# A change to a kernel

A Trainium2 kernel in Tile. Each change is traced through the code before it is run; then its result is given, and at the end why.

## The inputs

From the reference program:

~~~python
D_MODEL = 1024
BATCH = 1
SEQ = 512
DEPTH = 2
N_MIXERS = 2
EXPAND = 2
D_INNER = EXPAND * D_MODEL
HEAD_SIZE = 64
N_HEADS = D_INNER // HEAD_SIZE
LORA_DECAY = 64
LORA_A = 64
LORA_V = 32
N_LERP = 6
CONV_WIDTH = 3
N_RWKV = (DEPTH + 1) // 2
N_CONV = DEPTH // 2
RMS_EPS = 1e-6
GN_EPS = 64e-5
L2_EPS = 1e-12
DEPTH_2 = 1
CHUNK = 64
CONV_DIM = D_MODEL // 2
CONV_WIDTH_2 = 31
N_HEADS_2 = 8
HEAD_DIM = 64
ATT_DIM = N_HEADS_2 * HEAD_DIM
QBLOCK = 128
D_FF = ((8 * D_MODEL + 3 * 256 - 1) // (3 * 256)) * 256
EPS = 1e-6
IN_COLS = 2 * CONV_DIM + 3 * ATT_DIM + 2 * D_MODEL
_drawn_inputs = setup_inputs
def setup_inputs(seed=0):
    out = dict(first_inputs(seed))
    for name, value in second_inputs(seed + 1).items():
        if name != "x":
            out[name + "_2"] = value
    return out
def setup_inputs(seed=0):
    import zlib
    import numpy as np
    out = dict(_drawn_inputs(seed))
    spreads = {}
    factors = {'a_w1': 3.381,
     'a_w2': 3.38,
     'a_lnw': 3.843,
     'a_lnb': 3.817,
     'conv_ln_b_2': 5.103,
     'b_conv_branch_2': 2.964,
     'b_norm': 3.903}
    for name, (base, spread) in spreads.items():
        noise = np.random.default_rng([zlib.crc32(name.encode()), seed]).standard_normal(out[name].shape)
        drawn = base * np.exp(spread * noise) if base else spread * noise
        out[name] = __import__('jax').numpy.asarray(drawn.astype(out[name].dtype))
    for name, factor in factors.items():
        out[name] = (out[name] * factor).astype(out[name].dtype)
    return out
~~~

## The kernel

This version passes the check below. Parts that the changes do not touch are left out, as marked.

~~~python
from contextlib import ExitStack
from functools import partial
import concourse.bass as bass
import concourse.tile as tile
from concourse import mybir
from concourse._compat import with_exitstack
F32 = mybir.dt.float32
F32R = mybir.dt.float32r
I32 = mybir.dt.int32
AF = mybir.ActivationFunctionType
ALU = mybir.AluOpType
AX = mybir.AxisListType
PSUM = bass.MemoryType.PSUM
DRAM = bass.MemoryType.DRAM
P = 128
T = 512
NT = T // P
D = 1024
KD = D // P
DI = 2048
KI = DI // P
C = 64
NC = T // C
# ... lines 24 to 30 left out
class Products:
    def __init__(self, nc, wraw, whl, wx, psum, engines, count=0, run=1):
        self.nc, self.wraw, self.whl, self.wx, self.psum, self.engines = nc, wraw, whl, wx, psum, engines
# ... lines 34 to 36 left out
    def fetch(self, src, nk, nf, twice=False, pool=None):
        nc = self.nc
        i = self.count = self.count + 1
        raw = self.wx.tile([P, 1024], F32, tag="wr", name="wr", bufs=1) if i % 3 == 2 else \
            self.wraw.tile([P, 1024], F32, tag="wr", name="wr")
        src = src.rearrange("(k p) f -> p k f", p=P)
# ... lines 43 to 49 left out
    def high(self, raw, nk, n, pool):
        hi = pool.tile([P, 1024], F32R, tag="wh", name="wh")
        copy = self.nc.scalar.copy(out=hi[:, :n], in_=raw[:, :n])
# ... lines 53 to 56 left out
        lo = pool.tile([P, 1024], F32R, tag="wl", name="wl")
        for eng, sl in zip(self.engines, (slice(0, n // 2), slice(n // 2, n))):
            eng.tensor_tensor(out=lo[:, sl], in0=raw[:, sl], in1=hi[:, sl].bitcast(F32), op=ALU.subtract)
        return tuple(z[:, :n].rearrange("p (k f) -> p k f", k=nk) for z in (hi, lo))
    def load_chunk(self, src, nk, nf, twice=False, pool=None):
        f = self.fetch(src, nk, nf, twice, pool)
        return self.low(self.high(*f), *f)
    def dense_feat(self, ps, src, x, nk):
        nc = self.nc
        xh, xl = x
        wh, wl = self.load_chunk(src, nk, P)
# ... lines 68 to 72 left out
    def feat_group(self, ws, x, late=()):
        nc = self.nc
        xh, xl = x
        late = list(late)
        pss = [self.bank() for _ in ws]
        for half in range(2):
            sl = slice(half * 256, half * 256 + 256)
# ... lines 80 to 87 left out
    def dense_tok(self, pss, src, x, nk, done, tail=1, ahead=(), prep=None):
# ... lines 89 to 92 left out
        def mm(w, c, k, t):
            wh, wl = w
# ... lines 95 to 118 left out
    def out_proj(self, src, x, nk, first, finish, ahead=(), tail=3, prep=None):
# ... lines 120 to 125 left out
def two_block_kernel(ctx, tc, A, out):
# ... lines 127 to 133 left out
    wraw = ctx.enter_context(tc.tile_pool(name="wraw", bufs=2))
    whl = ctx.enter_context(tc.tile_pool(name="whl", bufs=2))
    small = ctx.enter_context(tc.tile_pool(name="small", bufs=2))
    dram = ctx.enter_context(tc.tile_pool(name="dram", bufs=1, space=DRAM))
# ... lines 138 to 140 left out
    def slot(i, dt=F32R, name=None):
        return rc.tile([P, KD, T], dt, tag=f"s{i}", name=name or f"s{i}")
    def split(hi, lo, src):
        copy = nc.scalar.copy(out=hi, in_=src)
# ... lines 145 to 181 left out
    def pack(name, items, pool, psum, prev=None):
        raw = pool.tile([P, P], F32, tag="pk", name=name + "_raw", bufs=4)
# ... lines 184 to 188 left out
        for key in items:
# ... lines 190 to 197 left out
        for key, o in offs.items():
# ... lines 199 to 209 left out
    kbD, zrD, nD = ([dram.tile([P, w], F32, tag=f"{n}{j}", name=f"{n}{j}") for j in range(KI)]
                    for n, w in (("kbD", 1024), ("zrD", 1024), ("nD", T)))
    with ExitStack() as rk_ctx:
# ... lines 213 to 232 left out
        kz = rk_ctx.enter_context(tc.tile_pool(name="kz", bufs=1))
        for name, shape in (("sums", [P, KI // 2, 2, NC, 2]), ("pcl", [P, KI // 2, 2, NC])):
            sconst[name] = kz.tile(shape, F32, tag=name, name=name)
        iv = rk_ctx.enter_context(tc.tile_pool(name="iv", bufs=1))
        shared = dict(xg=[], VU=[], y2=[])
# ... lines 238 to 241 left out
def pre_phase(nc, tc, A, E):
    pack, col, cols, slot, power, hid = (E[k] for k in ("pack", "col", "cols", "slot", "power", "hid"))
    wraw, whl, small, ident, ones, x_v = (E[k] for k in ("wraw", "whl", "small", "ident", "ones", "x_v"))
# ... lines 245 to 251 left out
    with ExitStack() as s:
        hp = s.enter_context(tc.tile_pool(name="hp", bufs=1))
        wx = s.enter_context(tc.tile_pool(name="wx0", bufs=2))
# ... lines 255 to 263 left out
        def lerp(out, idx, k, sl=slice(0, T)):
# ... lines 265 to 399 left out
        class Hidden:
# ... lines 401 to 404 left out
            def step(self, k):
                wh, wl = self.w
# ... lines 407 to 461 left out
        for i, (key, m, a) in enumerate((("a_w0", 0.5, None), ("a_a0", 0.5, None), ("a_ka", 0.5, None),
                                         ("a_ka", -0.5, 1.0))):
# ... lines 464 to 467 left out
        for b in range(0, P, 32):
            src = ident[b:b + 32, b:b + 32].rearrange("p (c u g) -> p c u g", u=1, g=4)
            nc.gpsimd.tensor_copy(out=turned[b:b + 32].rearrange("p c (u g) -> p c u g", g=4),
                                  in_=src.to_broadcast([32, 8, 8, 4]))
        nc.vector.transpose(out=xone, in_=turned)
        ahead["w"] = M.load_chunk(A["a_w_in"][0, 1][:, 0:P], KD, P, pool=whl)
# ... lines 474 to 478 left out
HEADS = (slice(0, 64), slice(64, 128))
# ... lines 480 to 483 left out
class Ops(list):
    def op(self, eng, cost, fn, pri, key, deps=(), use=(), new=(), dma=0.0, mode=None):
        self.append(dict(eng=eng, cost=cost, fn=fn, pri=pri, key=key, deps=deps, use=use, new=new, dma=dma, mode=mode,
                         j=key[0]))
def emit_ops(nc, tc, ops, bufs):
    ET = mybir.EngineType
    order = list_schedule(ops, bufs)
    with tc.manual_schedule(engines={ET.PE, ET.DVE, ET.Activation, ET.Pool, ET.SP}):
        for o in order:
            o["fn"]()
INVERSE = dict(Nq=2, dn=1, X32=1, xtmp=1, Xd=1, X64=2, XT=1, FT=1)
def inverse(nc, E, L, q, pm, deps=()):
    iv, nD, shared = E["iv"], E["nD"], E["shared"]
    rmask, xone = (E["sconst"][k] for k in ("rmask", "xone"))
    S = shared[q] = {}
    op, pri = L.op, 20 if q == 0 else q - 0.5
    def K(*a):
        return (q,) + a
    if "FT" not in shared:
        shared["FT"] = iv.tile([P, 17, 32], F32, tag="FT", name="FT")
        nc.gpsimd.memset(shared["FT"], 0.0)
    FT = shared["FT"]
    def ld_n():
# ... lines 507 to 513 stand in the diff
            nc.scalar.copy(out=N[:, :, 0:32], in_=N[:, :, 32:64])
        return go
    def dn(p):
        def go():
            if p == 0:
                S["dn"] = iv.tile([P, 2, 32, 32], F32, tag="dn", name="dn")
            src = S["N"][:, p].rearrange("p hd cp c -> p c (hd cp)")[:, 0:32, :]
            nc.vector.transpose(out=S["dn"][:, p].rearrange("p i (u g) -> p i u g", g=4),
                                in_=src.rearrange("p c (u o) -> p c u o", o=1).to_broadcast([P, 32, 8, 4]))
        return go
    def x32():
        S["X32"] = iv.tile([P, 2, 8, 32], F32, tag="X32", name="X32")
        nc.scalar.copy(out=S["X32"].rearrange("p j c r -> p j (c r)"),
# ... lines 527 to 530 left out
    def x_mul(i):
        def go():
            if i == 31:
                S["xtmp"] = iv.tile([P, 2, 80], F32, tag="xtmp", name="xtmp")
            w, c = 8 - i // 4, i // 4
            nc.vector.tensor_tensor(out=tmp(i),
                                    in0=S["dn"][:, :, i:i + 1, 0:i].to_broadcast([P, 2, w, i]),
                                    in1=S["X32"][:, :, c:, i:i + 1].to_broadcast([P, 2, w, i]), op=ALU.mult)
        return go
    def x_sub(i):
        def go():
            X = S["X32"][:, :, i // 4:, 0:i]
            nc.vector.tensor_tensor(out=X, in0=X, in1=tmp(i), op=ALU.subtract)
        return go
    for h in range(2):
        op("ACT", 0.6, n_diag(h), pri + 0.1, K("n_diag", h), [K("ld_n")], ["Nq"])
    for p in range(2):
        op("DVE", 1.15, dn(p), pri + 0.1, K("dn", p), [K("n_diag", 0), K("n_diag", 1)],
           ["Nq"] + (["dn"] if p else []), [] if p else ["dn"])
    op("ACT", 0.6, x32, pri, K("x32"), [], [], ["X32"])
    prev = [K("dn", 0), K("dn", 1), K("x32")]
    for i in range(31, 0, -1):
        cst = 0.08 + 2 * i * (8 - i // 4) / 960
        op("DVE", cst, x_mul(i), pri + 0.1, K("x_mul", i), prev,
# ... lines 555 to 558 left out
        def go():
            if p == 0:
                S["Xd"] = iv.tile([P, 2, 8, 32], F32, tag="Xd", name="Xd")
            nc.vector.transpose(out=S["Xd"][:, p].rearrange("p u (c g) -> p c u g", g=4),
                                in_=S["X32"][:, p].rearrange("p c (u g) -> p c u g", g=4))
        return go
    def place(b):
        def go():
            if b == 0:
                S["X64"] = iv.tile([P, 16, C], F32, tag="X64", name="X64", bufs=2)
                S["X"] = S["X64"].rearrange("p (j hd cp) c -> p j hd cp c", j=2, hd=2)
            nc.scalar.activation(out=S["X64"][:, :, 32 * b:32 * b + 32],
                                 in_=S["Xd"].rearrange("p j u c -> p (j u) c"), func=AF.Copy,
                                 scale=rmask[:, b:b + 1])
# ... lines 573 to 583 left out
    def ft_mm():
        N = S["N"].rearrange("p j hd cp c -> p (j hd cp) c")
# ... lines 586 to 591 left out
    def h_out(h):
        def go():
            r = slice(64 * h, 64 * h + 32)
            nc.scalar.activation(out=S["X64"][r, :, 32:64], in_=S["ps_h"][r], func=AF.Copy, scale=-1.0)
        return go
    for p in range(2):
        op("DVE", 0.43, xd(p), pri + 0.1, K("xd", p), prev, ["X32"] + (["Xd"] if p else []), [] if p else ["Xd"])
    for b in range(2):
        op("ACT", 0.6, place(b), pri + 0.1, K("place", b), [K("xd", 0), K("xd", 1)],
           ["Xd"] + (["X64"] if b else []), [] if b else ["X64"])
    op("DVE", 0.69, xt, pri + 0.1, K("xt"), [K("place", 0)], ["X64"], ["XT"])
    op("PE", 0.9, ft_mm, pri + 0.1, K("ft_mm"), [K("xt")], ["Nq", "XT"], ["m"], mode="q")
    op("ACT", 0.6, ft, pri + 0.1, K("ft"), [K("ft_mm")], [("m", "ft_mm")], ["FT"])
    op("PE", 0.9, h_mm, pri + 0.1, K("h_mm"), [K("ft"), K("place", 1)], ["FT", "X64"], ["m"], mode="q")
    for h in range(2):
        op("ACT", 0.6, h_out(h), pri + 0.1, K("h_out", h), [K("h_mm")], [("m", "h_mm"), "X64"])
# ... lines 608 to 614 left out
def gate_input(nc, L, E, key, deps, pri):
    rc, xgD, xg = E["rc"], E["xgD"], E["shared"]["xg"]
    def ld_xg(k):
        def go():
            if k == 0:
                xg.append(rc.tile([P, KD, T], F32R, tag="s2", name="xg_hi"))
                xg.append(rc.tile([P, KD, T], F32R, tag="s3", name="xg_lo"))
            nc.sync.dma_start(out=xg[1][:, k, :].bitcast(F32), in_=xgD[:, k, :])
        return go
    def xg_hi(k):
        def go():
            nc.scalar.copy(out=xg[0][:, k, :], in_=xg[1][:, k, :].bitcast(F32))
        return go
    def xg_lo(k):
        def go():
            nc.vector.tensor_tensor(out=xg[1][:, k, :], in0=xg[1][:, k, :].bitcast(F32),
                                    in1=xg[0][:, k, :].bitcast(F32), op=ALU.subtract)
        return go
    for k in range(KD):
# ... lines 634 to 644 stand in the diff
        def go():
            E["shared"]["VU"].append(iv.tile([P, NC, 2, C], F32, tag=f"VU{p}", name=f"VU{p}"))
            clear_own(nc, E["shared"]["VU"][p], p)
        return go
    def ld_v(p):
        def go():
            v_rows(nc, E["vD"], E["shared"]["VU"][p], p)
        return go
# ... lines 653 to 662 stand in the diff
    gmask = E["sconst"]["gmask"]
    reset, hind, rkind, half, sums, pcl = (E["sconst"][k] for k in ("reset", "hind", "rkind", "half", "sums", "pcl"))
    l2 = E["low_rank"]
    L = Ops()
    op = L.op
    with ExitStack() as s:
        sc = s.enter_context(tc.tile_pool(name="sc1", bufs=1))
        pl = s.enter_context(tc.tile_pool(name="pl", bufs=2, space=PSUM))
        pk = s.enter_context(tc.tile_pool(name="pk", bufs=2, space=PSUM))
        pn = s.enter_context(tc.tile_pool(name="pn", bufs=1, space=PSUM))
        pm = s.enter_context(tc.tile_pool(name="pm1", bufs=1, space=PSUM))
        bufs1 = dict(sg=2, dec=2, inv=1, tha=1, kmod=2, kap=1, ksq=1, kap_p=1, rkp=1, rt=2, N=2)
        def st(shape, name):
            return sc.tile(shape, F32, tag=name, name=name, bufs=bufs1[name])
        def chunks(t):
            return t.rearrange("p (c s) -> p c s", s=C)
        def build(j):
            S = {}
            f0, q, p = j * P, j // 2, j % 2
            mine, other = (slice(0, 4, 3), slice(1, 3)) if p == 0 else (slice(1, 3), slice(0, 4, 3))
            if j == 0:
                S.update(E["ahead"])
            def K(*a):
                return (j,) + a
# ... lines 687 to 690 left out
            for eng, cost, step, pri, key, deps, use, new in (
                    ("SP", 0.3, "load", j - 1.4, K("ld_l2"), [], [], ["l2r"]),
                    ("ACT", 0.31, "high", j - 0.5, K("l2h"), [K("ld_l2")], ["l2r"], ["l2h"]),
                    ("DVE", 0.33, "low", j - 0.5, K("l2l"), [K("l2h")], ["l2r", "l2h"], ["l2l"])):
                op(eng, cost if j else 0.0, partial(l2[step], S, j) if j else (lambda: None), pri, key, deps, use, new,
                   dma=0.7 if j else 0.0)
            def lora(i, x):
                def go():
                    ps = pl.tile([P, T], F32, tag="l", name=f"ps_l{i}")
                    nc.tensor.matmul(ps, S["lh"][:, i, :], x, start=True, stop=False)
                    nc.tensor.matmul(ps, l2lo[:, i, :], x, start=False, stop=True)
                    S[f"l{i}"] = chunks(ps)
                return go
            for i, x in enumerate((hidw, hida)):
                op("PE", 0.46, lora(i, x), j - 0.1 + 0.02 * i, K("lora", i), [K("l2l")], ["l2h", "l2l"], ["l"],
                   mode="w")
# ... lines 707 to 742 left out
            def ld_w(which):
                def go():
                    raw = S["raw", which] = wraw.tile([P, 1024], F32, tag="wr", name="wr")
                    nc.sync.dma_start(out=raw.rearrange("p (k f) -> p k f", k=KD),
                                      in_=A["a_w_in"][0, which][:, f0:f0 + P].rearrange("(k p) f -> p k f", p=P))
                return go
            def w_hi(which):
                def go():
                    S["wh", which] = whl.tile([P, 1024], F32R, tag="wh", name="wh")
                    nc.scalar.copy(out=S["wh", which], in_=S["raw", which])
                return go
            def w_lo(which, hf):
                def go():
                    if hf == 0:
                        S["wl", which] = whl.tile([P, 1024], F32R, tag="wl", name="wl")
                    sl = slice(T * hf, T * hf + T)
                    nc.vector.tensor_tensor(out=S["wl", which][:, sl], in0=S["raw", which][:, sl],
                                            in1=S["wh", which][:, sl].bitcast(F32), op=ALU.subtract)
                return go
            def dense(which, x, k):
                def go():
                    if k == 0:
                        S["ps", which] = pk.tile([P, T], F32, tag="k", name=f"ps_d{which}")
                    wh, wl = (S[n, which].rearrange("p (k f) -> p k f", k=KD) for n in ("wh", "wl"))
# ... lines 767 to 771 left out
            for o, which, x in ((0, 1, xk), (1, 0, xr)):
                p0 = j + 0.5 * o
                early = j == 0 and which == 1
                if early:
                    S["wh", 1], S["wl", 1] = (z.rearrange("p k f -> p (k f)") for z in E["ahead"]["w"])
                def go(f):
                    return (lambda: None) if early else f
                op("SP", 0.0 if early else 0.2, go(ld_w(which)), p0 - 1.3, K("ld_w", which), new=["wr"],
                   dma=0.0 if early else 2.5)
                op("ACT", 0.0 if early else 1.04, go(w_hi(which)), p0 - 0.3, K("w_hi", which), [K("ld_w", which)],
                   [("wr", "ld_w", which)], ["wh"])
                for hf in range(2):
                    op("DVE", 0.0 if early else 0.69, go(w_lo(which, hf)), p0 - 0.25, K("w_lo", which, hf),
                       [K("w_hi", which)] + ([K("w_lo", which, 0)] if hf else []),
                       [("wr", "ld_w", which), ("wh", "w_hi", which)] + ([("wl", "w_lo", which, 0)] if hf else []),
                       [] if hf else ["wl"])
                for k in range(KD):
                    n = KD * o + k
                    op("PE", 0.69, dense(which, x, k), p0 + k / 16, K("dense", n),
                       [K("w_lo", which, k // 4), K("lora", 1)] + ([K("dense", n - 1)] if n else []),
                       [("wh", "w_hi", which), ("wl", "w_lo", which, 0)] + ([("k", "dense", KD * o)] if k else []),
                       ["k"] if k == 0 else [], mode="w")
# ... lines 794 to 797 left out
            def kap():
                S["kap"] = st([P, NC, C], "kap")
                nc.scalar.activation(out=S["kap"], in_=kv(), func=AF.Copy, scale=col("a_kk", j))
            op("ACT", 0.57, kap, j + 0.45, K("kap"), [K("dense", 7)], [("k", "dense", 0)], ["kap"])
            def kmod():
                nc.vector.tensor_tensor(out=S["kmod"], in0=S["kmod"], in1=kv(), op=ALU.mult)
            op("DVE", 0.69, kmod, j + 0.45, K("kmod"), [K("dense", 7), K("kmod0")], [("k", "dense", 0), "kmod"])
            def ksq():
                S["ksq"] = st([P, NC, C], "ksq")
                nc.scalar.activation(out=S["ksq"], in_=S["kap"], func=AF.Square)
            op("ACT", 0.52, ksq, j + 0.48, K("ksq"), [K("kap")], ["kap"], ["ksq"])
            def kap_p():
                S["kap_p"] = st([P, NC, C], "kap_p")
                nc.vector.scalar_tensor_tensor(out=S["kap_p"], in0=S["tha"], scalar=1.0, in1=S["kap"], op0=ALU.add,
                                               op1=ALU.mult)
            op("DVE", 0.69, kap_p, j + 0.48, K("kap_p"), [K("kap"), K("tha")], ["kap", "tha"], ["kap_p"])
            def kb_b():
                nc.vector.tensor_tensor(out=blocks(S["KB"], mine), in0=pairs(S["kap_p"]), in1=pairs(S["inv"]),
                                        op=ALU.mult)
            op("DVE", 0.69, kb_b, j + 0.55, K("kb_b"), [K("kap_p"), K("inv"), K("kb_k")], ["inv", "kap_p", "KB"])
            def kb_k():
                S["KB"] = kz.tile([P, 1024], F32, tag="KB", name="KB", bufs=2)
                nc.vector.tensor_tensor(out=blocks(S["KB"], other), in0=pairs(S["kmod"]), in1=pairs(S["inv"]),
# ... lines 821 to 827 stand in the diff
            def zr_r():
                nc.vector.tensor_tensor(out=blocks(S["ZR"], other), in0=pairs(rv()), in1=pairs(S["dec"][:, :, 1:]),
                                        op=ALU.mult)
            op("DVE", 0.69, zr_r, j + 0.96, K("zr_r"), [K("dense", 15), K("zr_z")], [("k", "dense", 8), "dec", "ZR"])
            def rkp():
                S["rkp"] = st([P, NC, C], "rkp")
                nc.vector.tensor_tensor(out=S["rkp"], in0=rv(), in1=S["kmod"], op=ALU.mult)
            op("DVE", 0.69, rkp, j + 0.98, K("rkp"), [K("dense", 15), K("kmod")], [("k", "dense", 8), "kmod"], ["rkp"])
            def n_mm():
                ps = S["ps_n"] = pn.tile([P, 2, NC, C], F32, tag="n", name="ps_n")
                kb, zr = (S[n].rearrange("p (c s f) -> p c s f", c=NC, s=2) for n in ("KB", "ZR"))
                for c in range(NC):
# ... lines 840 to 843 left out
            op("PE", 0.45, n_mm, j + 1.3, K("n_mm"), [K("kb_b"), K("zr_z")], ["KB", "ZR"], ["n"], mode="q")
# ... lines 845 to 849 left out
            op("DVE", 0.69, n_mask, j + 1.3, K("n_mask"), [K("n_mm")], ["n"], ["N"])
# ... lines 851 to 853 left out
            op("DVE", 0.69, n_scale, j + 1.4, K("n_scale"), [K("n_mask"), K("sums")], ["N", "rt"])
            def store(src, dst):
                def go():
                    t = S[src]
                    nc.sync.dma_start(out=dst[j], in_=t if src != "N" else t.rearrange("p hd cp f -> p (hd cp f)"))
                return go
            op("SP", 0.2, store("KB", kbD), j + 0.9, K("st_kb"), [K("kb_b")], ["KB"], dma=2.5)
            op("SP", 0.2, store("ZR", zrD), j + 1.2, K("st_zr"), [K("zr_r")], ["ZR"], dma=2.5)
            op("SP", 0.2, store("N", nD), j + 1.5, K("st_n"), [K("n_scale")], ["N"], dma=1.3)
            def sums_mm():
                ps = S["ps_s"] = pn.tile([P, 2, NC, 2], F32, tag="s", name="ps_s")
                for c in range(NC):
# ... lines 866 to 870 left out
            op("PE", 1.0, sums_mm, j + 1.31, K("sums_mm"), [K("ksq"), K("rkp")], ["ksq", "rkp"], ["s"], mode="h")
# ... lines 872 to 874 left out
                                        op1=ALU.mult)
                nc.vector.reciprocal(out=rt, in_=rt)
                for h in range(2):
                    c0 = (h + p) % 2
                    nc.vector.tensor_copy(out=sums[HEADS[h], q, 1, 1 - c0::2, :], in_=S["ps_s"][HEADS[h], 1, 1 - c0::2, :])
                    nc.vector.tensor_copy(out=sums[HEADS[h], q, 0, c0::2, :], in_=rt[HEADS[h]])
            op("DVE", 1.0, sums_out, j + 1.35, K("sums"), [K("sums_mm")], ["s"], ["rt"])
# ... lines 882 to 889 stand in the diff
    gmask, sums, pcl = (E["sconst"][k] for k in ("gmask", "sums", "pcl"))
    L = Ops()
    op = L.op
    Q = KI // 2
    with ExitStack() as s:
        sc = s.enter_context(tc.tile_pool(name="sc2", bufs=1))
        pd = s.enter_context(tc.tile_pool(name="pd", bufs=1, space=PSUM))
        pm = s.enter_context(tc.tile_pool(name="pm", bufs=3, space=PSUM))
        pc = s.enter_context(tc.tile_pool(name="pc", bufs=1, space=PSUM))
        def st(shape, name, bufs=1, dt=F32):
            return sc.tile(shape, dt, tag=name, name=name, bufs=bufs)
        gs = [rc.tile([P, KD, T], F32, tag=f"s{b}", name=f"g{b}").rearrange("p k f -> p (k f)") for b in range(2)]
        Vs = E["shared"]["VU"] + [st([P, NC, 2, C], f"VU{b}") for b in (2, 3)]
# ... lines 903 to 906 left out
        def build(q):
            if q:
                inverse(nc, E, L, q, pm)
            S = E["shared"][q]
            def K(*a):
                return (q,) + a
            def G(p):
# ... lines 914 to 922 stand in the diff
                return t.rearrange("p (c s f) -> p c s f", c=NC, s=2)
            def ld_v(p):
                def go():
                    S["VU", p] = Vs[(2 * q + p) % 4]
                    v_rows(nc, vD, S["VU", p], 2 * q + p)
                return go
            def ld_vn():
                S["V"] = st([P, NC, 2, C], "V")
                for p in range(2):
                    v_rows(nc, vD, S["V"], 2 * q + p)
            loaded = q == 0
# ... lines 934 to 943 stand in the diff
                def go():
                    ps = [pm.tile([P, 4, 2, C], F32, tag="m", name=f"ps_g{hd}") for hd in range(2)]
                    S["gps", p, b] = ps
                    kb, zr = chunked(S["KB", p]), chunked(S["ZR", p])
                    for c in range(4 * b, 4 * b + 4):
                        for slot in range(2):
                            for hd in range(2):
# ... lines 951 to 954 left out
                def go():
                    m = gmask[:, 2 * C * p:2 * C * p + 4 * C]
                    nc.vector.tensor_tensor(
                        out=G(p)[:, hd, 4 * b:4 * b + 4, :, :].rearrange("p (a b) s f -> p a (b s f)", b=2),
                        in0=S["gps", p, b][hd].rearrange("p (a b) s f -> p a (b s f)", b=2), in1=over(m, 2),
                        op=ALU.mult)
                return go
            def kbt(p, b):
                def go():
                    ps = S["ps_t", p, b] = pm.tile([P, 4, P], F32, tag="m", name="ps_t")
                    for i in range(4):
                        nc.tensor.transpose(ps[:, i, :], chunked(S["KB", p])[:, 4 * b + i, :, :], ident)
                return go
            def kbt_out(p, b):
                def go():
                    if b == 0:
                        S["KBT", p] = st([P, NC, P], "KBT", 4)
                    nc.scalar.copy(out=S["KBT", p][:, 4 * b:4 * b + 4, :], in_=S["ps_t", p, b])
                return go
# ... lines 974 to 980 stand in the diff
                           [K("gram", p, b)], [("m", "gram", p, b), ("G", "gram", p, 0)])
            for p in range(2):
                for b in range(2):
                    op("PE", 0.44, kbt(p, b), q + 0.5, K("kbt", p, b), [K("gram", p, 1)], [] if loaded else [("KB", "ld_kb", p)],
                       ["m"] + ([] if b else ["KBT"]), mode="w")
                    op("ACT", 0.59, kbt_out(p, b), q + 0.5, K("KBT", p, b), [K("kbt", p, b)],
                       [("m", "kbt", p, b), ("KBT", "kbt", p, 0)])
# ... lines 988 to 1004 left out
            def z_state(c, y):
                def go():
                    for hd, p, u, v in each(c):
                        i, pa = (1 - own(p, c), v) if y else (own(p, c), u)
                        mm(wy(pa, hd, c, y), chunked(S["ZR", p])[HEADS[hd], c, i, :], S["St", c - 1][HEADS[hd], p, :])
                return go
            def wn(c):
                def go():
                    S["Wn"] = st([P, 2, C], "Wn", 2)
                    nc.scalar.activation(out=S["Wn"], in_=S["WY"][:, :, 2 * (c % 4), :], func=AF.Copy, scale=-1.0)
# ... lines 1015 to 1027 left out
                def go():
                    if c == NC - 1:
                        S["us"] = pc.tile([P, 2, 8, C], F32, tag="us", name="us")
                    for hd, p, u, v in each(c):
                        mm(S["us"][u, 0, hd, :], S["X"][u, p, hd, c // 2, :], S["Wn"][u, hd, :], c == NC - 1 and hd == 0)
                return go
            def u_out(c):
                def go():
                    S["U"] = st([P, 2, C], "UU", 2)
                    rn = sums[:, q, 0, c, :].rearrange("p (hd o) -> p hd o", o=1).to_broadcast([P, 2, C])
                    nc.vector.tensor_tensor(out=S["U"], in0=S["us"][:, 0, 0:2, :], in1=rn, op=ALU.mult)
                return go
            def s_add(c):
                def go():
                    for hd, p, u, v in each(c):
                        mm(S["us"][HEADS[hd], p, 2, :], S["KBT", p][u, c, HEADS[hd]], S["U"][u, hd, :])
                return go
            def s_new(c):
                def go():
                    S["St", c] = st([P, 2, C], "St", 2)
                    nc.vector.tensor_tensor(out=S["St", c], in0=S["us"][:, :, 2, :],
                                            in1=pcl[:, q, :, c:c + 1].to_broadcast([P, 2, C]), op=ALU.mult)
                return go
            def y_add(c):
                def go():
                    for hd, p, u, v in each(c):
                        mm(wy(v, hd, c, 1), G(p)[u, hd, c, 1 - own(p, c), :], S["U"][u, hd, :])
                return go
            def y_out(b):
                def go():
                    if b == 0:
                        S["Y"] = st([P, NC, 2, C], "Y", 2)
                    nc.scalar.copy(out=S["Y"][:, 4 * b:4 * b + 4, :, :].rearrange("p c hd f -> p hd c f"),
                                   in_=S["WY"][:, :, 1::2, :])
                return go
            zs = [] if loaded else [("ZR", "ld_zr", p) for p in range(2)]
# ... lines 1064 to 1066 left out
            for c in range(NC):
# ... lines 1068 to 1072 left out
                late = c in (0, 1, 2, 4, 5)
# ... lines 1074 to 1086 left out
                op("PE", 0.26, u_mm(c), e, K("u", c),
# ... lines 1088 to 1090 left out
                   mode="q")
# ... lines 1092 to 1103 left out
                def go():
                    if b == 0:
                        S["mu"], S["var"], S["r"] = (st([P, 2, 8], n, 2) for n in ("mu", "var", "r"))
                    mu = S["mu"][:, b, :]
                    nc.vector.tensor_reduce(out=mu, in_=heads_of("Y", b), axis=AX.X, op=ALU.add)
                    nc.vector.tensor_scalar(out=mu, in0=mu, scalar1=-1.0 / 64, scalar2=None, op0=ALU.mult)
# ... lines 1110 to 1113 left out
                def go():
                    scr = st([P, C], "scr")
                    nc.scalar.activation(out=scr, in_=heads_of("Y", b)[:, u, :], func=AF.Square,
                                         bias=S["mu"][:, b, u:u + 1], accum_out=S["var"][:, b, u:u + 1])
                return go
            def gn(b):
                def go():
                    v, r, mu = (S[n][:, b, :] for n in ("var", "r", "mu"))
                    nc.gpsimd.tensor_scalar(out=v, in0=v, scalar1=1.0 / 64, scalar2=64e-5, op0=ALU.mult, op1=ALU.add)
                    nc.gpsimd.tensor_tensor(out=r, in0=v, in1=mhalf[:, 0:1].to_broadcast([P, 8]), op=ALU.pow)
                    nc.gpsimd.tensor_tensor(out=mu, in0=mu, in1=r, op=ALU.mult)
                return go
            def scale(b, u):
                def go():
                    y = heads_of("Y", b)[:, u, :]
                    nc.scalar.activation(out=y, in_=y, func=AF.Identity, scale=S["r"][:, b, u:u + 1],
                                         bias=S["mu"][:, b, u:u + 1])
                return go
            def bonus(b):
                def go():
                    v = heads_of("V", b)
                    rk = sums[:, q, 1, 4 * b:4 * b + 4, :].rearrange("p c (hd o) -> p (c hd) o", o=1)
                    nc.vector.tensor_tensor(out=v, in0=v, in1=rk.to_broadcast([P, 8, C]), op=ALU.mult)
                return go
            def turn(b):
                def go():
                    for n in "VY":
                        ps = S["t" + n, b] = pm.tile([P, T], F32, tag="m", name="t" + n)
                        for i in range(4):
                            nc.tensor.transpose(ps[:, i * P:(i + 1) * P], S[n][:, 4 * b + i, :, :], ident)
# ... lines 1144 to 1149 left out
                def go():
                    if (p, b) == (0, 0):
                        S["yo"] = st([P, 2, T], "yo")
                    j = 2 * q + p
                    nc.scalar.activation(out=rows_of(p, b), in_=mine(S["tY", b], p), func=AF.Identity,
                                         scale=col("a_lnw", j), bias=col("a_lnb", j))
                return go
            def total(p, b):
                def go():
                    nc.vector.tensor_tensor(out=rows_of(p, b), in0=mine(S["tV", b], p), in1=rows_of(p, b), op=ALU.add)
                return go
            def y_store(p):
                def go():
                    nc.sync.dma_start(out=yD[(2 * q + p) * P:(2 * q + p + 1) * P, :], in_=S["yo"][:, p, :])
                return go
            e = q + 1.8
            for b in range(2):
                op("DVE", 0.9, mean(b), e, K("mean", b), [K("y_out", b)], ["Y"] + (["mu"] if b else []),
# ... lines 1168 to 1175 left out
                op("DVE", 0.69, bonus(b), e, K("bonus", b), [K("ld_vn")], ["V"])
                op("PE", 0.88, turn(b), e, K("turn", b), [K("bonus", b), K("scale", b, 7)], ["V", "Y"], ["m", "m"],
                   mode="w")
                for p in range(2):
                    f = (p, b) == (0, 0)
                    op("ACT", 0.36, affine(p, b), e, K("affine", p, b), [K("turn", b)] + ([] if f else [K("affine", 0, 0)]),
                       [("m", "turn", b)] + ([] if f else ["yo"]), ["yo"] if f else [])
                    op("DVE", 0.45, total(p, b), e, K("total", p, b), [K("affine", p, b)],
                       [("m", "turn", b), "yo"])
            for p in range(2):
                op("SP", 0.2, y_store(p), e, K("y_store", p), [K("total", p, 0), K("total", p, 1)], ["yo"], dma=1.0)
# ... lines 1187 to 1210 stand in the diff
                            S["ps"] = pd.tile([P, T], F32, tag="d", name="ps_g")
                        wh, wl = (S[n].rearrange("p (k f) -> p k f", k=KD) for n in ("wh", "wl"))
                        nc.tensor.matmul(S["ps"], wh[:, k, :], xg[0][:, k, :], start=k == 0, stop=False)
                        nc.tensor.matmul(S["ps"], wh[:, k, :], xg[1][:, k, :], start=False, stop=False)
                        nc.tensor.matmul(S["ps"], wl[:, k, :], xg[0][:, k, :], start=False, stop=k == KD - 1)
                    return go
                def silu():
                    S["sg"] = st([P, T], "sgt", 2)
                    nc.scalar.activation(out=S["sg"], in_=S["ps"], func=AF.Silu)
# ... lines 1220 to 1236 stand in the diff
                tile_ops(i)
        def first_rows():
            S, made = {}, E["shared"]["y2"]
            def ld(i):
                def go():
                    if i == 0:
                        S["in"] = rc.tile([P, KD, T], F32, tag="s0", name="y_in")
                    for b, src in enumerate((yD, sgD)):
                        nc.sync.dma_start(out=S["in"][:, 2 * i + b, :], in_=src[i * P:(i + 1) * P, :])
                return go
            def gated(i):
                def go():
                    y = S["in"][:, 2 * i, :]
                    nc.vector.tensor_tensor(out=y, in0=y, in1=S["in"][:, 2 * i + 1, :], op=ALU.mult)
                return go
            def high(i):
                def go():
                    if i == 0:
                        for b in range(2):
                            made.append(rc.tile([P, KD, T], F32R, tag=f"s{2 + b}", name=f"y_hl{b}"))
                    nc.scalar.copy(out=made[0][:, i, :], in_=S["in"][:, 2 * i, :])
                return go
            def low(i):
                def go():
                    nc.vector.tensor_tensor(out=made[1][:, i, :], in0=S["in"][:, 2 * i, :],
                                            in1=made[0][:, i, :].bitcast(F32), op=ALU.subtract)
                return go
            for i in range(4):
                op("SP", 0.4, ld(i), 40 + i, ("y", "ld", i), [(Q - 2, "y_add", NC - 1)] + ([("y", "ld", 0)] if i else []),
                   dma=2.0)
                op("DVE", 0.69, gated(i), 40 + i, ("y", "gated", i), [("y", "ld", i)])
                op("ACT", 0.6, high(i), 40 + i, ("y", "high", i),
                   [("y", "gated", i), (100 + KI - 1, "dense", 7)] + ([("y", "high", 0)] if i else []))
                op("DVE", 0.69, low(i), 40 + i, ("y", "low", i), [("y", "high", i)])
        for q in range(Q):
# ... lines 1272 to 1274 left out
        emit_ops(nc, tc, L, dict(KB=2, ZR=4, V=1, VU=4, m=3, G=4, KBT=4, wy=1, UU=2, **INVERSE,
                                 Wn=2, us=1, St=2, Y=2, mu=2, yo=1, wr=2, wh=2, wl=2, d=1, sgt=2))
# ... lines 1277 to 1281 left out
def list_schedule(ops, bufs):
# ... lines 1283 to 1317 left out
    end, rings, done_use, order, mode, held, pipe = {}, {}, {}, [], None, set(), 0.0
# ... lines 1319 to 1334 left out
    while True:
# ... lines 1336 to 1340 left out
        held, best = set(), None
# ... lines 1342 to 1372 left out
        if e == "PE":
            if o["mode"] != mode:
                cost += SWITCH
            mode = o["mode"]
# ... lines 1377 to 1399 left out
def post_phase(ctx, tc, A, out, E):
    nc = tc.nc
    col, ident, ones, split, slot = (E[k] for k in ("col", "ident", "ones", "split", "slot"))
    wraw, whl, x_v, after, yD, sgD = (E[k] for k in ("wraw", "whl", "x_v", "after", "yD", "sgD"))
# ... lines 1404 to 1407 left out
    small = ctx.enter_context(tc.tile_pool(name="small2", bufs=2))
    wx = ctx.enter_context(tc.tile_pool(name="wx", bufs=2))
# ... lines 1410 to 1413 left out
    def gain_tile(pool, key, load=True):
# ... lines 1415 to 1450 left out
    def residual_norm(pool, gain, hl, late):
# ... lines 1452 to 1458 left out
        def first(t, ps):
# ... lines 1460 to 1467 left out
    def two_norms(pool, gain, gain2, hl, late):
        s1, s2 = ([sums(n) for _ in range(NT)] for n in ("ss", "ss2"))
        xg = [None] * NT
        def half(t, ps, f):
            sl = slice(f * T, (f + 1) * T)
# ... lines 1473 to 1478 left out
        def first(t, ps):
# ... lines 1480 to 1501 left out
    def post_norm(pool, gain, done):
        ss = [sums("ss") for _ in range(NT)]
        gm = [None] * NT
        def half(t, ps, f):
            sl = slice(f * T, (f + 1) * T)
# ... lines 1507 to 1510 left out
        def first(t, ps):
# ... lines 1512 to 1517 left out
    with ExitStack() as s:
# ... lines 1519 to 1538 left out
        late = []
# ... lines 1540 to 1542 left out
    with ExitStack() as s:
        cp = s.enter_context(tc.tile_pool(name="cp", bufs=1))
# ... lines 1545 to 1547 left out
        with tc.tile_pool(name="cq", bufs=1) as cq:
# ... lines 1549 to 1571 left out
        def src(i):
            return w[:, i * P:(i + 1) * P]
        late = []
        ws = out_proj(A["b_w_out"][0], y2, KI, *two_norms(ep, gain, gain2, hl1, late), [src(i) for i in (4, 0, 5, 1)])
        late = [late[i] for i in (2, 4, 0, 1, 3, 5)]
# ... lines 1577 to 1581 left out
    with ExitStack() as s:
        mp = s.enter_context(tc.tile_pool(name="mp", bufs=1))
        conv = mp.tile([P, 4, T], F32, tag="conv", name="conv")
        at = tuple(mp.tile([P, 4, T], F32R, tag=f"at{i}", name=f"at{i}") for i in range(2))
# ... lines 1586 to 1588 left out
        with tc.tile_pool(name="mq", bufs=1) as mq:
# ... lines 1590 to 1670 left out
("ggg,cg,c", "c,cg,g", "c,cg,g", ",ng,g", "a,g,g", ",g,bbg", ",g,bbb", ",g,bbb")]
            attention(nc, tc, locals() | E)
        with tc.tile_pool(name="mr", bufs=1) as mq:
# ... lines 1674 to 1687 left out
    with ExitStack() as s:
        ep = s.enter_context(tc.tile_pool(name="ep3", bufs=1))
        gpost, gnext = gain_tile(ep, "norm_mix_post_2"), gain_tile(ep, "norm_ffn_pre_2")
        def next_norm(t, gm, r):
            ss = sums("ss2")
            for f in range(2):
                sl = slice(f * T, (f + 1) * T)
# ... lines 1695 to 1703 left out
        late = []
# ... lines 1705 to 1708 left out
    with ExitStack() as s:
# ... lines 1710 to 1713 left out
        with tc.tile_pool(name="fq", bufs=1) as fq:
# ... lines 1715 to 1727 left out
        def finish(t, gm, r):
            for f in range(2):
                sl = slice(f * T, (f + 1) * T)
# ... lines 1731 to 1734 left out
def attention(nc, tc, E):
    qT, kT, vt, at, mq, bank, filler, mark = (E[k] for k in ("qT", "kT", "vt", "at", "mq", "bank", "filler", "mark"))
    tri_neg, ones_neg, cmask, split, table, after = (E[k] for k in ("tri_neg", "ones_neg", "cmask", "split", "table",
                                                                    "after"))
    heads = {}
    def scores(hd):
        hp = slice(64 * (hd % 2), 64 * (hd % 2) + 64)
        i0 = hd // 2
        zs, sps = [None] * NT, [None] * NT
        b13 = bank("z13")
        for i in (0, 1, 3, 2):
# ... lines 1746 to 1750 left out
            if i == 1:
                first = mm
# ... lines 1753 to 1765 left out
    def weights(hd):
        hp = slice(64 * (hd % 2), 64 * (hd % 2) + 64)
        i0 = hd // 2
        zs, sps = heads[hd]
# ... lines 1770 to 1819 left out
~~~

## The check

Each version is built for the chip and then run in the instruction-level simulator with its race detector on. The run must end, and the outputs must be finite and agree with the reference within bounds. A version can fail by a data race, a semaphore race, a deadlock, NaN or inf, wrong values, a read of memory that it has not written, or a refusal by the build. The simulator fills memory that was never written with NaN and refuses most reads of bytes that still belong to an earlier tile. Tile gives a tile its slot at its first write; tiles of one tag take their slots in the order in which the code first writes them, while other ready work may be reordered; a deadlock over slots is found when the kernel is built. The race detector takes semaphore waits and drains, with what follows from them, as order. Queue order serves between TensorE's matmuls and transposes, except in the row-tile case below; on another engine it does not order a compute instruction's write after an earlier compute instruction's read, whatever the distance. It also counts as data races, when nothing orders them, two engines on one PSUM bank and 32-partition quadrant, reads included; two matmuls from different row tiles of one tiling mode into one bank and quadrant; and two Pool instructions in which different Q7 cores both read or both write the same 16 partitions, the cores being counted from each operand's start partition. A wait on an engine's compute instruction covers its earlier compute instructions. Most reads of SBUF or PSUM bytes last written under another tensor's name are refused, padding included.

## Change 1, to the kernel above

~~~diff
--- before.py
+++ after.py
@@ -507,7 +507,7 @@
         S["N"] = iv.tile([P, 2, 2, NT, C], F32, tag="Nq", name="Nq", bufs=2)
         for p in range(2):
             nc.sync.dma_start(out=S["N"][:, p].rearrange("p hd cp f -> p (hd cp f)"), in_=nD[2 * q + p])
-    op("SP", 0.4, ld_n, pri - 1.3, K("ld_n"), deps, [], ["Nq"], dma=2.5)
+    op("SP", 0.4, ld_n, pri - 1.3, K("ld_n"), [(0, n, 0, b) for n in ("gram", "kbt") for b in range(2)] if q == 2 else [(q - 1, "ld_n")] if q > 2 else deps, [], ["Nq"], dma=2.5)
     def n_diag(h):
         def go():
             N = S["N"].rearrange("p j hd cp c -> p (j hd cp) c")[64 * h + 32:64 * h + 64]
@@ -634,11 +634,35 @@
         L.op("SP", 0.2, ld_xg(k), pri, (key, "ld_xg", k), deps, dma=1.2)
         L.op("ACT", 0.62, xg_hi(k), pri, (key, "xg_hi", k), [(key, "ld_xg", k)])
         L.op("DVE", 0.69, xg_lo(k), pri, (key, "xg_lo", k), [(key, "xg_hi", k)])
-def first_loads(nc, L, E):
+def gate_weights(nc, A, E, op, i, S, key, pri, first=(), late=()):
+    wraw, whl = E["wraw"], E["whl"]
+    def K(*a):
+        return (key,) + a
+    def ld_w():
+        S["raw"] = wraw.tile([P, 1024], F32, tag="wr", name="wr")
+        nc.sync.dma_start(out=S["raw"].rearrange("p (k f) -> p k f", k=KD),
+                          in_=A["a_w_in"][0, 3][:, i * P:(i + 1) * P].rearrange("(k p) f -> p k f", p=P))
+    def w_hi():
+        S["wh"] = whl.tile([P, 1024], F32R, tag="wh", name="wh")
+        nc.scalar.copy(out=S["wh"], in_=S["raw"])
+    def w_lo(hf):
+        def go():
+            if hf == 0:
+                S["wl"] = whl.tile([P, 1024], F32R, tag="wl", name="wl")
+            sl = slice(T * hf, T * hf + T)
+            nc.vector.tensor_tensor(out=S["wl"][:, sl], in0=S["raw"][:, sl], in1=S["wh"][:, sl].bitcast(F32),
+                                    op=ALU.subtract)
+        return go
+    op("SP", 0.2, ld_w, pri - 1.0, K("ld_w"), first, [], ["wr"], dma=2.5)
+    op("ACT", 1.04, w_hi, pri - 0.3, K("w_hi"), [K("ld_w")] + list(late), ["wr"], ["wh"])
+    for hf in range(2):
+        op("DVE", 0.69, w_lo(hf), pri - 0.25, K("w_lo", hf), [K("w_hi")] + ([K("w_lo", 0)] if hf else []),
+           ["wr", "wh"] + (["wl"] if hf else []), [] if hf else ["wl"])
+def first_loads(nc, A, L, E):
     S, kz, iv = E["shared"][0], E["kz"], E["iv"]
-    def ld(tag, src, p, bufs):
+    def ld(tag, src, p, own_tag, bufs, pool=kz):
         def go():
-            S[tag, p] = kz.tile([P, 1024], F32, tag=tag, name=tag, bufs=bufs)
+            S[tag, p] = pool.tile([P, 1024], F32, tag=own_tag, name=tag, bufs=bufs)
             nc.sync.dma_start(out=S[tag, p], in_=src[p])
         return go
     def clear(p):
@@ -653,10 +677,14 @@
     for p in range(2):
         L.op("POOL", 1.1, clear(p), -5, (200, "clear", p))
         L.op("SP", 0.4, ld_v(p), 30, (200, "ld_v", p), [(200, "clear", p), (12, "dense", 0)], dma=0.7)
-        L.op("SP", 0.2, ld("KB", E["kbD"], p, 2), 31, (200, "ld_kb", p), [(15, "kb_b")], [], ["KB"], dma=2.5)
-        L.op("SP", 0.2, ld("ZR", E["zrD"], p, 4), 31, (200, "ld_zr", p), [(15, "zr_z"), (200, "ld_kb", p)], [], ["ZR"],
-             dma=2.5)
+        L.op("SP", 0.2, ld("ZR", E["zrD"], p, "ZR0", 2), 29, (200, "ld_zr", p), [(10 + p, "st_zr")], dma=2.5)
+    L.op("SP", 0.2, ld("KB", E["kbD"], 0, "Nq", 2, iv), 29, (200, "ld_kb", 0), [(0, "ld_n"), (12, "st_zr")], [], ["Nq"], dma=2.5)
+    L.op("SP", 0.2, ld("KB", E["kbD"], 1, "KB", 2), 31, (200, "ld_kb", 1), [(15, "kb_b")], [], ["KB"], dma=2.5)
     gate_input(nc, L, E, 200, [(15, "dense", 7)], 30.5)
+    for i in range(2):
+        E["shared"]["gw", i] = {}
+        gate_weights(nc, A, E, L.op, i, E["shared"]["gw", i], 201 + i, 30.2,
+                     [(15, "ld_w", 0)], [(15, "w_lo", 0, 1)])
 def chunk_phase(nc, tc, A, E):
     col, xr, xk, hidw, hida, wraw, whl, hid, kz, kbD, zrD, nD, l2lo = (
         E[k] for k in ("col", "xr", "xk", "hidw", "hida", "wraw", "whl", "hid", "kz", "kbD", "zrD", "nD", "l2lo"))
@@ -821,7 +849,7 @@
                                         op=ALU.mult)
             op("DVE", 0.69, kb_k, j + 0.52, K("kb_k"), [K("kmod"), K("inv")], ["kmod", "inv"], ["KB"])
             def zr_z():
-                S["ZR"] = kz.tile([P, 1024], F32, tag="ZR", name="ZR", bufs=4)
+                S["ZR"] = kz.tile([P, 1024], F32, tag="ZR1", name="ZR", bufs=2)
                 nc.vector.tensor_tensor(out=blocks(S["ZR"], mine), in0=pairs(S["kap"]), in1=pairs(S["dec"][:, :, 0:C]),
                                         op=ALU.mult)
             op("DVE", 0.69, zr_z, j + 0.53, K("zr_z"), [K("kap"), K("dec")], ["kap", "dec"], ["ZR"])
@@ -882,8 +910,8 @@
         for j in range(KI):
             build(j)
         inverse(nc, E, L, 0, pm, [(j, "st_n") for j in range(2)])
-        first_loads(nc, L, E)
-        emit_ops(nc, tc, L, dict(l=2, k=2, s=1, n=1, wr=2, wh=2, wl=2, KB=2, ZR=4, m=1, **bufs1, **INVERSE))
+        first_loads(nc, A, L, E)
+        emit_ops(nc, tc, L, dict(l=2, k=2, s=1, n=1, wr=2, wh=2, wl=2, KB=2, ZR=2, m=1, **bufs1, **INVERSE))
 def scan_phase(nc, tc, A, E):
     col, ident, mhalf, vD, xgD, yD, sgD, kbD, zrD, nD, rc, kz, wraw, whl = (
         E[k] for k in ("col", "ident", "mhalf", "vD", "xgD", "yD", "sgD", "kbD", "zrD", "nD", "rc", "kz", "wraw", "whl"))
@@ -914,9 +942,9 @@
                 g = (2 * q + p) % 4
                 return gs[g // 2][:, g % 2 * 2048:g % 2 * 2048 + 2048].rearrange("p (hd c s f) -> p hd c s f", hd=2,
                                                                                 c=NC, s=2)
-            def ld(tag, src, p, bufs):
-                def go():
-                    S[tag, p] = kz.tile([P, 1024], F32, tag=tag, name=tag, bufs=bufs)
+            def ld(tag, src, p, own_tag):
+                def go():
+                    S[tag, p] = kz.tile([P, 1024], F32, tag=own_tag, name=tag, bufs=2)
                     nc.sync.dma_start(out=S[tag, p], in_=src[2 * q + p])
                 return go
             def chunked(t):
@@ -934,10 +962,11 @@
             if loaded:
                 for p in range(2):
                     S["VU", p] = Vs[p]
+                op("SP", 0.0, lambda: None, -5, K("kb1_there"), dma=5.0)
             for p in range(0 if loaded else 2):
-                op("SP", 0.2, ld("KB", kbD, p, 2), q - 1.4, K("ld_kb", p),
+                op("SP", 0.2, ld("KB", kbD, p, "KB"), q - 1.4, K("ld_kb", p),
                    [] if q == 0 else [(0, "kbt", p, 1)] if q == 1 else [(q - 1, "ld_kb", p)], [], ["KB"], dma=2.5)
-                op("SP", 0.2, ld("ZR", zrD, p, 4), q - 1.4, K("ld_zr", p), [K("ld_kb", p)] + ([(0, "zs", NC - 1, y) for y in range(2)] if q == 2 else []), [], ["ZR"], dma=2.5)
+                op("SP", 0.2, ld("ZR", zrD, p, f"ZR{q % 2}"), q - 1.4, K("ld_zr", p), [K("ld_kb", p)] + ([(0, "zs", NC - 1, y) for y in range(2)] if q == 2 else []), [], ["ZR"], dma=2.5)
                 op("SP", 0.4, ld_v(p), q - 1.3, K("ld_v", p), [(0, "clear"), K("ld_zr", p)], [], ["VU"], dma=0.7)
             op("SP", 0.8, ld_vn, q + 1.3, K("ld_vn"), [(q, "u", 0)], [], ["V"], dma=1.4)
             def gram(p, b):
@@ -974,7 +1003,7 @@
             for p in range(2):
                 for b in range(2):
                     op("PE", 0.9, gram(p, b), q + 0.01 * (2 * p + b), K("gram", p, b),
-                       [], [] if loaded else [("KB", "ld_kb", p), ("ZR", "ld_zr", p)],
+                       [K("kb1_there")] if loaded and p else [], [] if loaded else [("KB", "ld_kb", p), ("ZR", "ld_zr", p)],
                        ["m", "m"] + ([] if b else ["G"]), mode="q")
                     for hd in range(2):
                         op("DVE", 0.69, mask(p, b, hd), q + 0.01 * (2 * p + b), K("mask", p, b, hd),
@@ -1187,24 +1216,10 @@
         xg = E["shared"]["xg"]
         def gate():
             def tile_ops(i):
-                S = {}
+                early = i < 2
+                S = E["shared"]["gw", i] if early else {}
                 def K(*a):
                     return (100 + i,) + a
-                def ld_w():
-                    S["raw"] = wraw.tile([P, 1024], F32, tag="wr", name="wr")
-                    nc.sync.dma_start(out=S["raw"].rearrange("p (k f) -> p k f", k=KD),
-                                      in_=A["a_w_in"][0, 3][:, i * P:(i + 1) * P].rearrange("(k p) f -> p k f", p=P))
-                def w_hi():
-                    S["wh"] = whl.tile([P, 1024], F32R, tag="wh", name="wh")
-                    nc.scalar.copy(out=S["wh"], in_=S["raw"])
-                def w_lo(hf):
-                    def go():
-                        if hf == 0:
-                            S["wl"] = whl.tile([P, 1024], F32R, tag="wl", name="wl")
-                        sl = slice(T * hf, T * hf + T)
-                        nc.vector.tensor_tensor(out=S["wl"][:, sl], in0=S["raw"][:, sl],
-                                                in1=S["wh"][:, sl].bitcast(F32), op=ALU.subtract)
-                    return go
                 def dense(k):
                     def go():
                         if k == 0:
@@ -1220,17 +1235,14 @@
                 def sg_store():
                     nc.sync.dma_start(out=sgD[i * P:(i + 1) * P, :], in_=S["sg"])
                 p0 = 1.2 + i / 2
-                at = max(0.0, (i - 1) * Q / (KI - 1))
-                when = [(int(at), "u_out", int((at % 1) * 8))] if i else []
-                op("SP", 0.2, ld_w, p0 - 1.0, K("ld_w"), [], [], ["wr"], dma=2.5)
-                op("ACT", 1.04, w_hi, p0 - 0.3, K("w_hi"), [K("ld_w")], ["wr"], ["wh"])
-                for hf in range(2):
-                    op("DVE", 0.69, w_lo(hf), p0 - 0.25, K("w_lo", hf), [K("w_hi")] + ([K("w_lo", 0)] if hf else []),
-                       ["wr", "wh"] + (["wl"] if hf else []), [] if hf else ["wl"])
+                at = (i - 2) * Q / (KI - 2)
+                when = [] if early else [(int(at), "u_out", int((at % 1) * 8))]
+                if not early:
+                    gate_weights(nc, A, E, op, i, S, 100 + i, p0, (), [(98 + i, "dense", 7)] if i < 4 else [])
                 for k in range(KD):
                     op("PE", 0.69, dense(k), p0 + k / 16, K("dense", k),
-                       [K("w_lo", k // 4)] + ([K("dense", k - 1)] if k else when),
-                       ["wh", "wl"] + (["d"] if k else []), [] if k else ["d"], mode="w")
+                       ([] if early else [K("w_lo", k // 4)]) + ([K("dense", k - 1)] if k else when),
+                       ([] if early else ["wh", "wl"]) + (["d"] if k else []), [] if k else ["d"], mode="w")
                 op("ACT", 0.5, silu, p0 + 0.5, K("silu"), [K("dense", 7)], ["d"], ["sgt"])
                 op("SP", 0.2, sg_store, p0 + 0.5, K("sg_store"), [K("silu")], ["sgt"], dma=1.0)
             for i in range(KI):
~~~

### Trace

1. The hunks in order.
- `ld_n`: new deps for q == 2 (`gram`, `kbt` of pair 0, p 0) and q > 2 (previous `ld_n`); tag `Nq`, pool `iv`.
- `gate_weights`: the gate's weight load and split as a function; tags `wr`, `wh`, `wl`, 2 slots each.
- `first_loads`: ZR of pair 0 moves to tag `ZR0` (2 slots), KB p 0 to tag `Nq`, KB p 1 stays on `KB`; gate tiles 0 and 1 are loaded in the chunk phase.
- `zr_z`: tag `ZR1`, 2 slots; scheduler count ZR=2.
- Scan `ld`: ZR tag `ZR{q % 2}`, 2 slots.
- `kb1_there`: an op that emits nothing; `gram` p 1 of pair 0 depends on it.
- Gate: tiles 0 and 1 use the early weights; tiles 2 and 3 get `late` deps; `when` is recomputed.

2. Space and shapes. ZR was 4 × 4096 B; `ZR0` plus `ZR1` is 2 × 4096 + 2 × 4096 B, the same 16384 B. The N tile is 2·2·4·64·4 = 4096 B, the KB tile 1024·4 = 4096 B, both with bufs=2, so `Nq` does not grow. `gate_weights` repeats the removed instructions on the same engines with the same dtypes. No PSUM tag changes.

3. DRAM order of the earlier loads. Can `ld_zr` p, which reads `zrD[p]`, be emitted before `st_zr` of j = p? Its dep is `(10 + p, "st_zr")`. ZR has 2 slots, so `zr_z` of j = 2 needs the slot that `st_zr` of 0 releases, and `st_zr` of 10 lies far behind that. `ld_kb` 0 reads `kbD[0]` after `(12, "st_zr")`; `zr_z` 12 follows the release of earlier ZR tiles, whose `n_mm` needs KB tiles in a 2-slot ring that `st_kb` of 0 released. Each of `kbD[j]`, `zrD[j]` is its own DRAM tile, so Tile draws the read-after-write wait on the store's completion. Closed.

4. `Nq` in the chunk phase. First writes: N0 (`ld_n`, q 0), then KB00, ordered by dep `(0, "ld_n")`. Two tiles, two slots. N0's readers (`n_diag`, `dn`, `ft_mm`) all belong to `inverse(…0…)` in this phase. KB00 stays live into the scan phase.

5. `Nq` in the scan phase, where the scheduler starts with Nq=2 and no record of KB00.
- N1: `deps=()`; takes N0's slot, already released.
- N2: needs KB00's slot. KB00's readers are `gram(0, b)` and `kbt(0, b)`, b = 0, 1; the dep list `(0, n, 0, b)` names exactly those four.
- Could N1 come after N2? N1 is ready at once with priority 0.5 − 1.3, while N2 waits for four PE ops; SP takes N1 first.
- N3 follows N2 by dep and needs N1's slot; the ring of 2 holds it until N1's `use` ops finish. N5 needs N3's, N7 needs N5's, likewise.
Do the four PE ops need anything behind N2 on SP? `gram` p 0 reads KB00 and ZR00, loaded earlier. `kbt` p 0 depends on `gram(0, 1)` only. No cycle.

6. `KB` ring (2 slots). Chunk phase: KB0 … KB15, then KB01 after `(15, "kb_b")`, still with `new=["KB"]`; it takes KB14's slot. Scan: KB(1,0) needs KB15's slot, released in the chunk phase; its dep `(0, "kbt", 0, 1)` is merely later than needed. KB(1,1) needs KB01's slot; dep `(0, "kbt", 1, 1)`. Is `kbt(1, 0)` emitted by then? It has the same deps and priority; should it come later on PE, it needs `m` and KBT slots and KB01, none from SP behind this load, so the load only waits. From q = 2 on the ring is modelled as before.

7. `ZR1` in the chunk phase: tiles j = 0 … 15 in 2 slots, count ZR=2 agrees. Accessors are `zr_z`, `zr_r`, `n_mm`, `st_zr`, each with `ZR` in `use` or `new`. `n_mm` j needs `kb_b` j and `zr_z` j, neither of which needs ZR j+2. The chain `zr_z` j+2 ← `st_zr` j ← `zr_r` j ← `dense` 15 of j has no ZR input. `ld_zr` on `ZR0` has `new` empty and takes two fresh slots.

8. ZR in the scan phase, count ZR=4 against two tags of 2.
- q 1 → `ZR1`: slots of ZR14, ZR15, released.
- q 2 → `ZR0`: slots of ZR00, ZR01; dep `(0, "zs", 7, y)`, the last readers.
- q 3 → `ZR1`: slots of q 1. In the ring, allocations run (1,0), (1,1), (2,0), (2,1), then (3,0) waits for (1,0), the same tile Tile waits for.
- q 7 → `ZR1`, q 5's slots; four back again.
This needs the pairs allocated in q order. `ld_zr` (q, p) follows `ld_kb` (q, p), chained in q; `ld_kb`(q+1, 0) needs KB(q, 0) released by `gram` and `kbt`, and `gram` uses ZR(q, 0). For p crossing: (q+1, 0) before (q, 1)? `ld_kb`(q,1) and `ld_zr`(q,1) carry priority q − 1.4, one below those of pair q+1. The tie rules of `list_schedule` are left out; the priorities printed give the order assumed.

9. Early gate weights. Deps `(15, "ld_w", 0)` and `(15, "w_lo", 0, 1)`: is (15, which 0) the last chunk weight? `which` 1 has p0 = j, `which` 0 has j + 0.5, so it is last of j = 15. Rings: raw G0 takes the slot of raw(15,1), G1 that of raw(15,0); `wh` G0 waits for `dense` 0–7 of j 15, `wh` G1 for `dense` 8–15, all modelled with `new=["wh"]`, `["wl"]`. `w_hi` G comes after `w_hi`(15,0) through the late dep, and after `w_hi`(15,1) if that precedes; `dense` 8 chains on `dense` 7, and priority 14.7 precedes 15.2. The two G tiles stay held at the end with no later chunk allocation wanting them. `use` names `wr`, `wh` resolve by key 201 + i, one tile each.

10. Gate in the scan phase. Tile 2's `w_hi` has dep `(100, "dense", 7)`, tile 3's `(101, "dense", 7)`; these are the last readers of the early `wh` and `wl`. Could G1 be written before G0? Both have equal priority 30.2 and G0 is listed first; even reversed, `dense` of 101 is ready early at p0 1.7 and needs bank `d`, freed by `silu` of 100 on ACT at priority 1.7, ready together with tile 2's `w_hi` (1.9) and ahead of it; tile 2's `when` is `(0, "u_out", 0)`. `ld_w` of tiles 2, 3 take raw slots freed by `w_lo` G. `when`: i 2 → (0, 0); i 9 → at 4.0, (4, 0); i 15 → 7.43, (7, 3); all exist. `xg` is made in the chunk phase as before.

11. `kb1_there` emits no instruction; it only shifts the schedule. The real order of `gram` p 1 after the KB01 load is Tile's read-after-write wait. `S["KB", 0]` is a tile named KB, fully written by its DMA before any read.

12. Weighing. Semaphores are all Tile's; no race, space or unwritten-read fault was found. The remaining exposure is a slot deadlock where the scheduler's rings differ from the tags. The riskiest new access is N2's load into KB00's `Nq` slot, closed by the q == 2 dep list on `ld_n`; the early `wh` slots are closed by `[(98 + i, "dense", 7)]`. The forecast is a pass, with deadlock at build as the next possibility.

Verdict before the run: it passes the check (chance of passing: 80 in 100).

### Result

The version deadlocked.

~~~text
DeadlockException: Deadlock detected!
Tile KB_4656 (needed by I-4657, InstDMACopy from kernel.py::948) is waiting for a slot of tag 'KB' (without tag= or offset=, a tile's tag is its name) of pool 'kz' (bufs=2); all of that tag's slots are held by KB_4028, KB_4102.
Tile wh_4268 (needed by I-4269, InstTensorCopy from kernel.py::647) is waiting for a slot of tag 'wh' (without tag= or offset=, a tile's tag is its name) of pool 'whl' (bufs=2); all of that tag's slots are held by wh_3785, wh_4095.
If the tiles on a line above must be live at the same time, raise bufs= for their tag or give some of them another tag.
  line 1828, in kernel: with tile.TileContext(nc, schedule_with_timeline_sim=True) as tc:
~~~

## Trying a fix

The message blocks a `w_hi` of `gate_weights` (line 647) on slots of `wh_3785` and `wh_4095`; `KB_4656` (scan `ld`, line 948) is likely a later load behind the stalled queues. The scan scheduler starts with two free `wh` places and no record of the early gate tiles. Only i = 2 and 3 get `[(98 + i, "dense", 7)]`. While tile 3 waits for `(101, "dense", 7)`, tile 4, without such a dep, may take the second modelled place. Its slot is really still held, likely by early tile 1 (`wh_3785`) beside tile 2 (`wh_4095`). `dense` of 101 needs bank `d` from `silu` of 100, which can queue behind that `w_hi` on ACT. A repair can bind every later `w_hi` to the readers of the tile two before it; this also covers `wl`.

~~~diff
--- before.py
+++ after.py
@@ -1239,5 +1239,5 @@
                 when = [] if early else [(int(at), "u_out", int((at % 1) * 8))]
                 if not early:
-                    gate_weights(nc, A, E, op, i, S, 100 + i, p0, (), [(98 + i, "dense", 7)] if i < 4 else [])
+                    gate_weights(nc, A, E, op, i, S, 100 + i, p0, (), [(98 + i, "dense", 7)])
                 for k in range(KD):
                     op("PE", 0.69, dense(k), p0 + k / 16, K("dense", k),
~~~

Every gate tile from 2 on now follows the last `dense` of the tile two before it. At most one even and one odd tile hold `wh` and `wl`, whatever order the scheduler picks, so two slots suffice. No instruction or space is added and each dep points to a lower tile, so no cycle of deps arises. The order of all ops may shift, which could expose the `ZR` count of 4 against two tags of 2, or a `KB` slot fault that the first one hid. Chance of passing: 77 in 100.

The patched version passed the check.

The run confirms that the wider dep list clears the deadlock, and with it the check passes; the assignment of `wh_3785` to tile 1 stays a reading, as `list_schedule` is left out, and the patched version was not run on a chip. The try's remark that `silu` of 100 can queue behind the blocked `w_hi` is not borne out. Tile 4's `w_hi` needs the `wr` slot that tile 2's `w_lo` frees, and tile 2's `w_hi` follows `(100, "dense", 7)`, which is all that `silu` of 100 depends on, at a lower priority number. What keeps the rest of `dense` of 101 behind the blocked `w_hi` is not in the message; other PE work that needs a later ACT result would do it, but the emitted order is not printed. The patch cures the fault for the check. It keeps the early loads whole, and in tile order the ring of 2 asks for the same waits. `ZR=4` in the scan's `emit_ops`, against two tags of 2, was not tested alone.

## Why change 1 failed

The rule comes from the message and `tc.manual_schedule`: a first write waits for a free slot of its tag, in the emitted order. Where the scheduler's count promises a slot that is still held, a dep must therefore put the first write behind the holder's last use, or that last use must need nothing that stands behind the write. Before the change, every gate tile was allocated in the scan phase through `new=["wh"]`, so the ring of 2 counted all of them, and no gate tile came in from the chunk phase.

On a chip. The build stops while the instructions are being ordered, so no program exists and nothing reaches a chip.

The trace in hindsight. Step 10 went wrong. It checked "Tile 2's `w_hi` has dep `(100, "dense", 7)`, tile 3's `(101, "dense", 7)`" and visited no later tile's `w_hi`. It took for granted that tile 3 takes the second `wh` slot before tile 4. No printed dep says so: the tail `if i < 4 else []` leaves tile 4's `w_hi` its `ld_w` as only dep, and that load needs one `wr` slot, which tile 2's `w_lo` can free whether or not tile 3 has moved.

"`dense` of 101 is ready early at p0 1.7" speaks of its start, but the guard waits for its end. That is eight ops of 0.69 behind `silu` of 100, against 1.04 + 2 × 0.69 + 0.2 + 2.5 for tile 2's split, tile 4's load issue and its transfer, by the costs printed.

Step 8 asked the overtaking question for ZR; for `wh`, step 10 asked it of the two early tiles but not of tiles 3 and 4. Step 12 calls the slots "closed by `[(98 + i, "dense", 7)]`", a quotation that drops the condition. The patched version makes that quotation true for every tile from 2 on.

To carry over. When tiles are carried into a phase whose schedule counts their tag's slots as free, and hand-written deps guard the slots, check every later allocation of that tag, not only the first `bufs` of them. An unguarded later one can overtake a guarded one that is waiting.
